# A change to a kernel

A Trainium2 kernel in Tile for eight cores. Each change is traced through the code before it is run; then its result is given, and at the end why.

## The inputs

From the reference program:

~~~python
D_MODEL = 1024
BATCH = 1
SEQ = 2048
DEPTH = 1
RMS_EPS = 1e-6
BRANCH_WIDTH = 512
N_BRANCH = 3
A_HEADS = 8
A_HEAD_DIM = 64
A_WIDTH = A_HEADS * A_HEAD_DIM
Q_BLOCK = 128
POOL_WINDOWS = (2, 4, 8, 16)
B_GROUPS = 4
B_GROUP_DIM = 128
B_WIDTH = B_GROUPS * B_GROUP_DIM
C_GROUPS = 4
C_GROUP_DIM = 128
C_WIDTH = C_GROUPS * C_GROUP_DIM
C_CHUNK = 128
OFF_Q = 0
OFF_K = OFF_Q + A_WIDTH
OFF_V = OFF_K + A_WIDTH
OFF_F = OFF_V + A_WIDTH
OFF_P = OFF_F + A_HEADS
OFF_U = OFF_P + B_WIDTH
OFF_SV = OFF_U + C_WIDTH
OFF_G = OFF_SV + C_WIDTH
D_IN = OFF_G + N_BRANCH * D_MODEL
N_EXPERT_GROUPS = 4
EXPERTS_PER_GROUP = 8
N_EXPERTS = N_EXPERT_GROUPS * EXPERTS_PER_GROUP
TOP_K = 2
D_EXPERT = 256
MOE_BLOCK = 256
kernel_name = 'hybrid_fox_pool_sgu_hiermoe'
_drawn_inputs = setup_float32
def setup_float32(seed: int = 0) -> dict:
    key = jax.random.key(0)
    ks = jax.random.split(key, 24)
    f32 = jnp.float32
    def nrm(k, shape, fan_in):
        return jax.random.normal(k, shape, f32) * (fan_in ** -0.5)
    def gain(k, shape):
        return 1.0 + 0.02 * jax.random.normal(k, shape, f32)
    return {
        'x': jax.random.normal(ks[0], (BATCH, SEQ, D_MODEL), f32),
        'g_mix': gain(ks[1], (DEPTH, D_MODEL)),
        'w_in': nrm(ks[2], (DEPTH, D_MODEL, D_IN), D_MODEL),
        'b_fgate': jax.random.uniform(ks[3], (DEPTH, A_HEADS), f32, 1.0, 5.0),
        'b_gate': 0.02 * jax.random.normal(ks[4], (DEPTH, N_BRANCH, D_MODEL), f32),
        'g_q': gain(ks[5], (DEPTH, A_HEAD_DIM)),
        'g_k': gain(ks[6], (DEPTH, A_HEAD_DIM)),
        'w_pool': nrm(ks[7], (DEPTH, B_GROUPS, B_GROUP_DIM, B_GROUP_DIM), B_GROUP_DIM),
        's_pool': gain(ks[8], (DEPTH, B_WIDTH)),
        'g_sgu': gain(ks[9], (DEPTH, C_WIDTH)),
        'w_sgu': nrm(ks[10], (DEPTH, C_GROUPS, C_CHUNK, C_CHUNK), C_CHUNK),
        'b_sgu': gain(ks[11], (DEPTH, C_GROUPS, C_CHUNK)),
        'w_branch': nrm(ks[12], (DEPTH, N_BRANCH, BRANCH_WIDTH, D_MODEL), BRANCH_WIDTH),
        'w_out': nrm(ks[13], (DEPTH, D_MODEL, D_MODEL), D_MODEL),
        'g_ffn': gain(ks[14], (DEPTH, D_MODEL)),
        'w_rg': nrm(ks[15], (DEPTH, D_MODEL, N_EXPERT_GROUPS), D_MODEL),
        'b_rg': 0.01 * jax.random.normal(ks[16], (DEPTH, N_EXPERT_GROUPS), f32),
        'w_re': nrm(ks[17], (DEPTH, D_MODEL, N_EXPERTS), D_MODEL),
        'b_re': 0.01 * jax.random.normal(ks[18], (DEPTH, N_EXPERTS), f32),
        'w1': nrm(ks[19], (DEPTH, N_EXPERTS, D_MODEL, D_EXPERT), D_MODEL),
        'w3': nrm(ks[20], (DEPTH, N_EXPERTS, D_MODEL, D_EXPERT), D_MODEL),
        'w2': nrm(ks[21], (DEPTH, N_EXPERTS, D_EXPERT, D_MODEL), D_EXPERT),
    }
def setup_float32(seed=0):
    import zlib
    import numpy as np
    out = dict(_drawn_inputs(seed))
    spreads = {}
    factors = {'b_gate': 4.178,
     'g_q': 8.0,
     'g_k': 8.0,
     's_pool': 13.511,
     'g_sgu': 24.88,
     'b_sgu': 17.294,
     'b_rg': 33.595,
     'b_re': 20.592,
     'g_ffn': 4.711}
    for name, (base, spread) in spreads.items():
        noise = np.random.default_rng([zlib.crc32(name.encode()), seed]).standard_normal(out[name].shape)
        drawn = base * np.exp(spread * noise) if base else spread * noise
        out[name] = __import__('jax').numpy.asarray(drawn.astype(out[name].dtype))
    for name, factor in factors.items():
        out[name] = (out[name] * factor).astype(out[name].dtype)
    return out
def setup_inputs():
    return {k: jnp.asarray(v).astype(jnp.bfloat16) for k, v in setup_float32(0).items()}
~~~

## The kernel

This version passes the check below.

~~~python
import numpy as np
import concourse.bass as bass
import concourse.tile as tile
from concourse import mybir
F32 = mybir.dt.float32
F16 = mybir.dt.float16
BF = mybir.dt.bfloat16
U32 = mybir.dt.uint32
ALU = mybir.AluOpType
ACT = mybir.ActivationFunctionType
AX = mybir.AxisListType
RG = [list(range(8))]
EPS = 1e-6
NEG = -60000.0
def input_shard_spec():
    return {}
def kernel(tc, ins, outs):
    nc = tc.nc
    out = outs[0]
    V, S, G, PE, SP = nc.vector, nc.scalar, nc.gpsimd, nc.tensor, nc.sync
    pid = SP.partition_id()
    corr = np.ones((8, 4, 16), np.float32)
    for g, w in enumerate((2, 4, 8, 16)):
        for t in range(16):
            corr[0, g, t] = w / min(t + 1, w)
    corr_d = nc.inline_tensor(corr.reshape(8, 64), name="corr_tab")
    hm = np.ones((8, 16, 1), np.float32)
    hm[0] = 0.0
    hm_d = nc.inline_tensor(hm, name="halo_tab")
    with (
        tc.tile_pool(name="per", bufs=1) as per,
        tc.tile_pool(name="wts", bufs=1) as wts,
        tc.tile_pool(name="ps", bufs=1, space=bass.MemoryType.PSUM) as ps,
        tc.tile_pool(name="dram", bufs=1, space=bass.MemoryType.DRAM) as dram,
    ):
        def pst(tag, shape=(128, 512), dt=F32, bufs=2):
            return ps.tile(list(shape), dt, name="ps" + tag, tag=tag, bufs=bufs)
        def psA(shape=(128, 512), dt=F32, name="psA"):
            psA.n += 1
            return pst("S1" if psA.n % 2 else "S2", shape, dt)
        psA.n = 0
        def psT(shape, dt=F16, name="psT"):
            return pst("F", shape, dt)
        def psO(shape=(128, 512), dt=F32, name="psO"):
            return pst("O", shape, dt)
        def wslot(shape, name):
            n = int(np.prod(shape[1:]))
            t = wts.tile([128, 8192], BF, name=name, tag="w", bufs=6)
            v = t[0:shape[0], 0:n]
            if len(shape) == 3:
                return v.rearrange("p (a b) -> p a b", a=shape[1])
            return v.rearrange("p (a b c) -> p a b c", a=shape[1], b=shape[2])
        ET = mybir.EngineType
        order = tc.manual_schedule(engines={ET.PE, ET.Activation, ET.DVE, ET.SP})
        order.__enter__()
        xa = per.tile([128, 2, 1024], BF, name="xa")
        xv = ins["x"][0, bass.ds(pid * 256, 256), :].rearrange("(p i) d -> p i d", i=2)
        gmix = per.tile([128, 1024], BF, name="gmix")
        xh = per.tile([16, 1024], BF, name="xh")
        SP.dma_start(xa[:, 0, :], xv[:, 0, :])
        SP.dma_start(gmix[:], ins["g_mix"][0:1, :].partition_broadcast(128))
        SP.dma_start(xa[:, 1, :], xv[:, 1, :])
        SP.dma_start(xh[:], ins["x"][0, bass.ds(((pid + 7) % 8) * 256 + 240, 16), :])
        hm_sb = per.tile([16, 1], F32, name="hm_sb")
        SP.dma_start(hm_sb[:], hm_d[bass.ds(pid, 1), :, :].rearrange("o p c -> (o p) c"))
        w_in = ins["w_in"]
        def wcols(c0, n):
            return w_in[0, :, c0:c0 + n].rearrange("(k p) c -> p k c", p=128)
        wqk = wslot([128, 8, 8, 128], "wqk")
        fr = tc.alloc_tile_pool(name="front", bufs=1)
        mi = tc.alloc_tile_pool(name="mid", bufs=1)
        sp_ = tc.alloc_tile_pool(name="stage", bufs=1)
        stg = sp_.tile([128, 2, 2, 8, 256], BF, name="stg")
        for hf in range(2):
            for wh in range(2):
                SP.dma_start(stg[:, hf, wh], wcols(wh * 512 + hf * 256, 256))
        rows = per.tile([32, 128], BF, name="rows")
        wf = per.tile([128, 8, 8], BF, name="wf")
        bfb = per.tile([128, 8], BF, name="bfb")
        gq = per.tile([128, 1], BF, name="gq")
        gk = per.tile([128, 1], BF, name="gk")
        with nc.allow_non_contiguous_dma(reason="small"):
            SP.dma_start(gq[0:64, :], ins["g_q"][0:1, :].rearrange("o d -> d o"))
            SP.dma_start(gk[0:64, :], ins["g_k"][0:1, :].rearrange("o d -> d o"))
            SP.dma_start(wf[:], wcols(1536, 8))
            SP.dma_start(bfb[:], ins["b_fgate"][0:1, :].partition_broadcast(128))
        wvp = wslot([128, 2, 8, 512], "wvp")
        SP.dma_start(wvp[:, 0], wcols(1024, 512))
        SP.dma_start(wvp[:, 1], wcols(1544, 512))
        SP.dma_start(rows[0:24, :], ins["b_gate"][0].rearrange("b (k d) -> (b k) d", d=128))
        SP.dma_start(rows[24:28, :], ins["s_pool"][0:1, :].rearrange("o (k d) -> (o k) d", d=128))
        wus = wslot([128, 2, 8, 512], "wus")
        SP.dma_start(wus[:, 0], wcols(2056, 512))
        SP.dma_start(wus[:, 1], wcols(2568, 512))
        wpool = per.tile([128, 4, 128], BF, name="wpool")
        SP.dma_start(wpool[:], ins["w_pool"][0].rearrange("g c d -> c g d"))
        wsgu = per.tile([128, 4, 128], BF, name="wsgu")
        SP.dma_start(wsgu[:], ins["w_sgu"][0].rearrange("g t s -> t g s"))
        gsgu = per.tile([128, 512], BF, name="gsgu")
        SP.dma_start(gsgu[:], ins["g_sgu"][0:1, :].partition_broadcast(128))
        bsg = per.tile([1, 4, 128], BF, name="bsg")
        SP.dma_start(bsg[:], ins["b_sgu"][0:1, :, :])
        corr_sb = per.tile([128, 64], F32, name="corr_sb")
        SP.dma_start(corr_sb[:], corr_d[bass.ds(pid, 1), :].partition_broadcast(128))
        S.preload_act_table_set("natural_log_exp_and_others")
        ones32 = per.tile([128, 128], F32, name="ones32")
        V.memset(ones32[:], 1.0)
        epst = per.tile([128, 1], F32, name="epst")
        V.memset(epst[:], EPS)
        warm = per.tile([128, 512], F16, name="warm")
        V.memset(warm[:], 0.0)
        id32 = per.tile([128, 128], F32, name="id32")
        G.affine_select(out=id32[:], in_=ones32[:], pattern=[[-1, 128]], compare_op=ALU.is_equal, fill=0.0, base=0, channel_multiplier=1)
        id16 = per.tile([128, 128], F16, name="id16")
        V.tensor_copy(id16[:], id32[:])
        idb = per.tile([128, 128], BF, name="idb")
        V.tensor_copy(idb[:], id32[:])
        bones = per.tile([128, 128], F16, name="bones")
        V.memset(bones[:], 0.0)
        V.memset(bones[0:64, 0:64], 1.0)
        V.memset(bones[64:128, 64:128], 1.0)
        nhalf = per.tile([128, 4], F32, name="nhalf")
        G.memset(nhalf[:], -0.5)
        ones16 = per.tile([128, 128], F16, name="ones16")
        V.memset(ones16[:], 1.0)
        onesb = per.tile([1, 128], BF, name="onesb")
        V.memset(onesb[:], 1.0)
        zero32 = per.tile([128, 128], F32, name="zero32")
        V.memset(zero32[:], 0.0)
        tri32 = per.tile([128, 128], F32, name="tri32")
        G.affine_select(out=tri32[:], in_=ones32[:], pattern=[[1, 128]], compare_op=ALU.is_ge, fill=0.0, base=0, channel_multiplier=-1)
        trib = per.tile([128, 128], BF, name="trib")
        G.affine_select(out=trib[:], in_=ones32[:], pattern=[[1, 128]], compare_op=ALU.is_ge, fill=0.0, base=0, channel_multiplier=-1)
        mqk = per.tile([128, 128], F16, name="mqk")
        G.affine_select(out=mqk[:], in_=zero32[:], pattern=[[-1, 128]], compare_op=ALU.is_ge, fill=NEG, base=0, channel_multiplier=1)
        mkq = per.tile([128, 128], F16, name="mkq")
        G.affine_select(out=mkq[:], in_=zero32[:], pattern=[[1, 128]], compare_op=ALU.is_ge, fill=NEG, base=0, channel_multiplier=-1)
        tris16 = per.tile([128, 128], F16, name="tris16")
        G.affine_select(out=tris16[:], in_=ones32[:], pattern=[[1, 128]], compare_op=ALU.is_gt, fill=0.0, base=0, channel_multiplier=-1)
        iota32 = per.tile([128, 128], mybir.dt.int32, name="iota32")
        G.iota(iota32[:], pattern=[[1, 128]], base=0, channel_multiplier=0)
        iota16 = per.tile([128, 128], F16, name="iota16")
        G.tensor_copy(iota16[:], iota32[:])
        tok32 = per.tile([128, 16], mybir.dt.int32, name="tok32")
        G.iota(tok32[:], pattern=[[128, 16]], base=1, channel_multiplier=1)
        tok16 = per.tile([128, 16], F16, name="tok16")
        G.tensor_copy(tok16[:], tok32[:])
        H2 = dram.tile([2048, 1024], F16, name="H2")
        Zs = [nc.dram_tensor("Z%d" % c, [2048, 512], F16) for c in range(2)]
        gate_d = dram.tile([128, 16], F16, name="gate_d")
        gffn = per.tile([128, 1024], BF, name="gffn")
        brt = per.tile([128, 36], BF, name="brt")
        x1 = per.tile([128, 2, 1024], F32, name="x1")
        w_r = per.tile([128, 8, 36], F32, name="w_r")
        w_rb = per.tile([128, 8, 36], BF, name="w_rb")
        qA = fr.tile([128, 2048], F16, name="qA")
        kA = fr.tile([128, 2048], F16, name="kA")
        G.memset(qA[64:128, :], 0.0)
        G.memset(qA[64:66, :], 1.0)
        G.memset(kA[64:128, :], 0.0)
        G.memset(kA[96:98, :], 1.0)
        ybT = fr.tile([128, 4, 256], F16, name="ybT")
        ycT = fr.tile([128, 4, 256], F16, name="ycT")
        hT = fr.tile([128, 8, 272], F16, name="hT")
        vR = fr.tile([128, 8, 2, 33], F32, name="vR")
        def keep_warm(n, tag="O"):
            for _ in range(n):
                z = pst(tag)
                PE.matmul(z[:], warm[:, 0:128], warm[:], start=True, stop=True)
        keep_warm(20)
        def rms_rows(xt, n, dst, gain, mask=None):
            sq = mi.tile([128, 1024], F32, name="sq", tag="sq", bufs=1)
            ss = mi.tile([128, 1], F32, name="ss", tag="ss", bufs=3)
            S.activation(sq[0:n, :], xt, ACT.Square, accum_out=ss[0:n, :])
            rs = mi.tile([128, 1], F32, name="rs", tag="rs", bufs=3)
            S.activation(rs[0:n, :], ss[0:n, :], ACT.Ln, scale=1.0 / 1024, bias=epst[0:n, :])
            S.activation(rs[0:n, :], rs[0:n, :], ACT.Exp, scale=-0.5)
            if mask is not None:
                V.tensor_tensor(rs[0:n, :], rs[0:n, :], mask, op=ALU.mult)
            V.scalar_tensor_tensor(dst, xt, rs[0:n, :], gain, op0=ALU.mult, op1=ALU.mult)
        for i in range(2):
            h = mi.tile([128, 1024], F16, name="h", tag="h", bufs=2)
            rms_rows(xa[:, i, :], 128, h[:], gmix[:])
            pt = psT([128, 8, 128])
            for k in range(8):
                PE.transpose(pt[:, k, :], h[:, k * 128:(k + 1) * 128], id16[:])
            keep_warm(10 if i == 0 else 6)
            (V.tensor_copy if i == 0 else S.copy)(hT[:, :, 16 + i:272:2], pt[:])
        for hf in range(2):
            for wh in range(2):
                V.tensor_copy(wqk[:, :, hf * 4:(hf + 1) * 4, wh * 64:(wh + 1) * 64], stg[:, hf, wh].rearrange("p k (h d) -> p k h d", h=4))
        sp_.release()
        gqk = mi.tile([128, 1], F32, name="gqk")
        G.memset(gqk[:], 1.0)
        gqt = mi.tile([128, 1], F32, name="gqt")
        V.tensor_tensor(gqt[0:64, :], gq[0:64, :], gk[0:64, :], op=ALU.mult)
        V.tensor_scalar(gqk[0:64, :], gqt[0:64, :], 0.125, None, op0=ALU.mult)
        qkT = mi.tile([128, 8, 256], F16, name="qkT")
        def qk_proj(hp):
            z = pst("S2" if hp < 2 else "S1", (128, 2, 256))
            for s in range(2):
                hd = hp * 2 + s
                for k in range(8):
                    PE.matmul(z[:, s, :], wqk[:, k, hd, :], hT[:, k, 16:272], start=(k == 0), stop=(k == 7))
            sq = mi.tile([128, 512], F16, name="sqq", tag="sqq", bufs=2)
            S.activation(sq[:], z[:].rearrange("p s t -> p (s t)"), ACT.Square, scale=0.125)
            return z, sq
        def qk_norm(hp, z, sq):
            ss = pst("O")
            PE.matmul(ss[:], bones[:], sq[:], start=True, stop=True)
            r = mi.tile([128, 512], F32, name="rqk", tag="rqk", bufs=2)
            S.activation(r[:], ss[:], ACT.Ln, bias=epst[:])
            S.activation(r[:], r[:], ACT.Exp, scale=-0.5)
            V.scalar_tensor_tensor(qkT[:, 2 * hp:2 * hp + 2, :].rearrange("p s t -> p (s t)"), z[:].rearrange("p s t -> p (s t)"), gqk[:], r[:], op0=ALU.mult, op1=ALU.mult)
        vx = mi.tile([128, 8, 2, 33], F32, name="vx")
        def v_proj(i):
            tsl = slice(16 + i * 128, 16 + (i + 1) * 128)
            z = psT([128, 512], F32)
            for k in range(8):
                PE.matmul(z[:], hT[:, k, tsl], wvp[:, 0, k, :], start=(k == 0), stop=(k == 7))
            V.tensor_copy(vx[:, :, i, 0:32].bitcast(F16), z[:].rearrange("p (h d) -> p h d", h=8))
        st = qk_proj(0)
        for hp in range(4):
            if hp < 3:
                nx = qk_proj(hp + 1)
            else:
                v_proj(0)
            qk_norm(hp, *st)
            st = nx
        zf = psO([128, 2, 8])
        for i in range(2):
            for k in range(8):
                PE.matmul(zf[:, i, :], hT[:, k, 16 + i * 128:16 + (i + 1) * 128], wf[:, k, :], start=(k == 0), stop=(k == 7))
        v_proj(1)
        fy = mi.tile([128, 2, 8], F32, name="fy")
        V.tensor_tensor(fy[:], zf[:], bfb[:].unsqueeze(1).to_broadcast([128, 2, 8]), op=ALU.add)
        fa = mi.tile([128, 2, 8], F32, name="fa")
        S.activation(fa[:], fy[:], ACT.Abs)
        S.activation(fa[:], fa[:], ACT.Exp, scale=-1.0)
        S.activation(fa[:], fa[:], ACT.Ln, bias=1.0)
        V.scalar_tensor_tensor(vx[:, :, :, 32].rearrange("p h i -> p i h"), fy[:], 0.0, fa[:], op0=ALU.min, op1=ALU.subtract)
        SP.dma_start(gate_d[0:1, 0:8], vx[0:1, 0, 0:2, 32].bitcast(F16) if False else vx[0:1, 0, 1, 29:33].bitcast(F16))
        with tc.collective(replica_groups=RG, shared_outs=[qA[0:64, :], kA[0:64, :], vR[:]], sems=2) as cc:
            cc.remote_dma_broadcast_einops(qA[0:64, :].rearrange("p (r t) -> p r t", r=8), qkT[0:64, :, :], remote_sem=cc.sems[0], rearrange="R p S t -> S p R t")
            cc.remote_dma_broadcast_einops(kA[0:64, :].rearrange("p (r t) -> p r t", r=8), qkT[64:128, :, :], remote_sem=cc.sems[0], rearrange="R p S t -> S p R t")
            cc.remote_dma_broadcast_einops(vR[:].rearrange("p r i d -> p r (i d)"), vx[:].rearrange("p r i d -> p r (i d)"), remote_sem=cc.sems[1], rearrange="R p S x -> S p R x")
            cc.wait_inc(cc.sems[0], 32, acquire=[qA[0:64, :], kA[0:64, :]])
            cc.wait_inc(cc.sems[1], 16, acquire=[vR[:]])
        wgb = wslot([128, 2, 8, 512], "wgb")
        wgc = wslot([128, 2, 8, 512], "wgc")
        wbc = wslot([128, 2, 4, 1024], "wbc")
        for c in range(2):
            SP.dma_start(wgb[:, c], wcols(3080 + (2 + c) * 512, 512))
            SP.dma_start(wgc[:, c], wcols(3080 + (4 + c) * 512, 512))
            for b in range(2):
                SP.dma_start(wbc[:, b, :, c * 512:(c + 1) * 512], ins["w_branch"][0, 1 + b, :, c * 512:(c + 1) * 512].rearrange("(k p) d -> p k d", p=128))
        hh_ = mi.tile([16, 1024], F16, name="hh_")
        rms_rows(xh[:], 16, hh_[:], gmix[0:16, :], mask=hm_sb[:])
        pt = psT([128, 8, 16])
        for k in range(8):
            PE.transpose(pt[:, k, :], hh_[:, k * 128:(k + 1) * 128], id16[0:16, 0:16])
        V.tensor_copy(hT[:, :, 0:16], pt[:])
        S.preload_act_table_set("gelu_apprx_tanh_and_others")
        wga = wslot([128, 2, 8, 512], "wga")
        for c in range(2):
            SP.dma_start(wga[:, c], wcols(3080 + c * 512, 512))
        mi.release()
        m2 = tc.alloc_tile_pool(name="mid2", bufs=1)
        ptv = psT([128, 32], BF)
        PE.transpose(ptv[:, 0:28], rows[0:28, :], idb[0:28, 0:28])
        bgh = fr.tile([128, 24], F32, name="bgh")
        V.tensor_scalar(bgh[:], ptv[:, 0:24], 0.5, None, op0=ALU.mult)
        spl = fr.tile([128, 4], F32, name="spl")
        V.tensor_copy(spl[:], ptv[:, 24:28])
        uT = m2.tile([128, 4, 256], F32, name="uT")
        for g in range(4):
            z = psA((128, 256))
            for k in range(8):
                PE.matmul(z[:], wus[:, 0, k, g * 128:(g + 1) * 128], hT[:, k, 16:272], start=(k == 0), stop=(k == 7))
            S.activation(uT[:, g, :], z[:], ACT.Gelu_apprx_tanh)
        vA = fr.tile([128, 16, 128], F16, name="vA")
        G.memset(vA[:, :, 64:128], 1.0)
        vR2 = vR[:].rearrange("p r i d -> p (r i) d")
        lf = fr.tile([128, 16], F32, name="lf")
        V.tensor_copy(lf[:], vR2[:, :, 32])
        lfs = fr.tile([128, 16], F32, name="lfs")
        V.tensor_tensor_scan(lfs[:], ones32[:, 0:16], lf[:], 0.0, op0=ALU.mult, op1=ALU.add)
        V.tensor_tensor(lfs[:], lfs[:], lf[:], op=ALU.subtract)
        cp = psO([128, 16])
        PE.matmul(cp[:], tri32[:], lf[:], start=True, stop=False)
        PE.matmul(cp[:], ones32[:], lfs[:], start=False, stop=True)
        ncs = fr.tile([128, 16], F32, name="ncs")
        V.tensor_scalar(ncs[:], cp[:], -1.0, None, op0=ALU.mult)
        chl = fr.tile([128, 16, 2], F16, name="chl")
        V.tensor_copy(chl[:, :, 0], ncs[:])
        V.tensor_tensor(chl[:, :, 1], ncs[:], chl[:, :, 0], op=ALU.subtract)
        V.tensor_copy(vA[:, :, 0:64], vR2[:, :, 0:32].bitcast(F16))
        pool16 = m2.tile([128, 4, 256], F16, name="pool16")
        wcT = m2.tile([128, 4, 128], BF, name="wcT")
        m3 = tc.alloc_tile_pool(name="mid3", bufs=1)
        pT = m3.tile([128, 4, 272], F32, name="pT")
        for g in range(4):
            z = psA((128, 272))
            for k in range(8):
                PE.matmul(z[:], wvp[:, 1, k, g * 128:(g + 1) * 128], hT[:, k, :], start=(k == 0), stop=(k == 7))
            V.tensor_copy(pT[:, g, :], z[:])
        for c in range(4):
            pc = pst("S1", (66, 512))
            for m in range(4):
                PE.matmul(pc[64:66, m * 128:(m + 1) * 128], chl[:, c * 4 + m, :], id16[:], start=True, stop=True)
            (S.copy if c % 2 else V.tensor_copy)(kA[64:66, c * 512:(c + 1) * 512], pc[64:66, :])
        wba = wslot([64, 8, 1024], "wba")
        SP.dma_start(wba[:], ins["w_branch"][0, 0].rearrange("(h p) d -> p h d", p=64))
        lv = []
        prev, g0 = pT, 0
        for lvl in range(4):
            st = 1 << lvl
            n = 4 - lvl
            cur = m3.tile([128, n, 272], F32, name="lv%d" % lvl)
            off = 0 if lvl == 0 else 1
            V.tensor_tensor(cur[:, :, 2 * st - 1:272], prev[:, off:, 2 * st - 1:272], prev[:, off:, st - 1:272 - st], op=ALU.add)
            lv.append(cur)
            prev = cur
        for g in range(4):
            V.tensor_tensor(lv[g][:, 0, 16:32], lv[g][:, 0, 16:32], corr_sb[:, g * 16:(g + 1) * 16], op=ALU.mult)
            V.scalar_tensor_tensor(pool16[:, g, :], lv[g][:, 0, 16:272], 1.0 / (2 << g), pT[:, g, 16:272], op0=ALU.mult, op1=ALU.subtract)
        ptw = psT([128, 4, 128], BF)
        for g in range(4):
            PE.transpose(ptw[:, g, :], wsgu[:, g, :], idb[:])
        V.tensor_tensor(wcT[:], ptw[:], trib[:].unsqueeze(1).to_broadcast([128, 4, 128]), op=ALU.mult)
        m3.release()
        def branch_ends():
            vv = m2.tile([128, 2, 512], F16, name="vv")
            for i in range(2):
                tsl = slice(16 + i * 128, 16 + (i + 1) * 128)
                z = pst("F")
                for k in range(8):
                    PE.matmul(z[:], hT[:, k, tsl], wus[:, 1, k, :], start=(k == 0), stop=(k == 7))
                    if k % 2 == 1:
                        yield
                sg = m2.tile([128, 512], F32, name="sg", tag="sg", bufs=2)
                S.activation(sg[:], z[:], ACT.Gelu_apprx_tanh)
                sq = m2.tile([128, 512], F32, name="sqv", tag="sqv", bufs=1)
                V.tensor_tensor(sq[:], sg[:], sg[:], op=ALU.mult)
                ss = m2.tile([128, 4], F32, name="ss4", tag="ss4", bufs=2)
                V.tensor_reduce(ss[:], sq[:].rearrange("p (h d) -> p h d", h=4), axis=AX.X, op=ALU.add)
                V.tensor_scalar(ss[:], ss[:], 1.0 / 128, EPS, op0=ALU.mult, op1=ALU.add)
                G.tensor_tensor(ss[:], ss[:], nhalf[:, 0:4], op=ALU.pow)
                for g in range(4):
                    gs = slice(g * 128, (g + 1) * 128)
                    V.scalar_tensor_tensor(vv[:, i, gs], sg[:, gs], ss[:, g:g + 1], gsgu[:, gs], op0=ALU.mult, op1=ALU.mult)
            S.preload_act_table_set("exp_and_others")
            for g in range(4):
                z = pst("F", (128, 256))
                PE.matmul(z[:], wpool[:, g, :], pool16[:, g, :], start=True, stop=True)
                S.activation(ybT[:, g, :], z[:], ACT.Copy, scale=spl[:, g:g + 1])
            for g in range(4):
                z = pst("F", (128, 256))
                for i in range(2):
                    zz = z[:, i * 128:(i + 1) * 128]
                    PE.matmul(zz, vv[:, i, g * 128:(g + 1) * 128], wcT[:, g, :], start=True, stop=False)
                    PE.matmul(zz, onesb[:], bsg[:, g, :], start=False, stop=True)
                V.tensor_tensor(ycT[:, g, :], uT[:, g, :], z[:], op=ALU.mult)
                yield
        la = tc.alloc_tile_pool(name="late", bufs=1)
        ga = la.tile([128, 8, 256], F32, name="ga")
        acc = la.tile([128, 8, 256], F32, name="acc")
        mT = la.tile([128, 8, 256], F16, name="mT")
        yT = la.tile([64, 2048], F16, name="yT")
        yaT = la.tile([64, 8, 256], F16, name="yaT")
        EW = []
        def filler():
            for d in range(8):
                ds = slice(d * 128, (d + 1) * 128)
                ms = slice((d % 4) * 128, (d % 4 + 1) * 128)
                z = pst("F", (128, 2, 256))
                gt = la.tile([128, 2, 256], F32, name="gt", tag="gt", bufs=2)
                for b, w in enumerate((wgb, wgc)):
                    for k in range(8):
                        PE.matmul(z[:, b, :], w[:, d // 4, k, ms], hT[:, k, 16:272], start=(k == 0), stop=(k == 7))
                        if k % 4 == 3:
                            yield
                    S.activation(gt[:, b, :], z[:, b, :], ACT.Tanh, scale=0.5, bias=bgh[:, 8 + 8 * b + d:9 + 8 * b + d])
                z = pst("F", (128, 2, 256))
                for b, y in enumerate((ybT, ycT)):
                    for k in range(4):
                        PE.matmul(z[:, b, :], wbc[:, b, k, ds], y[:, k, :], start=(k == 0), stop=(k == 3))
                    yield
                t2 = la.tile([128, 2, 256], F32, name="t2", tag="t2", bufs=2)
                V.scalar_tensor_tensor(t2[:], gt[:], 1.0, z[:], op0=ALU.add, op1=ALU.mult)
                G.tensor_tensor(acc[:, d, :], t2[:, 0, :], t2[:, 1, :], op=ALU.add)
            for e in range(2):
                t = wslot([128, 4, 8, 256], "e13_%d" % e)
                EW.append(t)
                for q in range(4):
                    src = ins["w3" if q % 2 else "w1"][0, bass.ds(pid + 8 * (e * 2 + q // 2), 1), :, :]
                    SP.dma_start(t[:, q], src.rearrange("o (k p) f -> p (o k) f", p=128))
            t = wslot([128, 4, 2, 1024], "e2")
            EW.append(t)
            for g in range(4):
                SP.dma_start(t[:, g], ins["w2"][0, bass.ds(pid + 8 * g, 1), :, :].rearrange("o (k p) f -> p (o k) f", p=128))
            for dp in range(4):
                z = pst("F", (128, 2, 256))
                for s in range(2):
                    d = dp * 2 + s
                    ms = slice((d % 4) * 128, (d % 4 + 1) * 128)
                    for k in range(8):
                        PE.matmul(z[:, s, :], wga[:, d // 4, k, ms], hT[:, k, 16:272], start=(k == 0), stop=(k == 7))
                        if k % 4 == 3:
                            yield
                    S.activation(ga[:, d, :], z[:, s, :], ACT.Tanh, scale=0.5, bias=bgh[:, d:d + 1])
        fill = filler()
        def pad(n):
            for _ in range(n):
                next(fill, None)
        nms = {}
        def pass1(c):
            nm = la.tile([128, 4], F32, name="nm", tag="nm", bufs=2)
            nms[c] = nm
            for m in range(4):
                i = c * 4 + m
                pm = la.tile([128, 4], F32, name="pm", tag="pm", bufs=4)
                for kc in range(c + 1):
                    diag = kc == c
                    w = (m + 1) * 128 if diag else 512
                    s = pst("S1")
                    PE.matmul(s[:, 0:w], qA[:, i * 128:(i + 1) * 128], kA[:, kc * 512:kc * 512 + w], start=True, stop=True)
                    if diag:
                        PE.matmul(s[:, m * 128:w], id16[:], mqk[:], start=False, stop=True, skip_group_check=True)
                    V.tensor_reduce(pm[:, kc:kc + 1], s[:, 0:w], axis=AX.X, op=ALU.max)
                    yield
                V.tensor_reduce(nm[:, m:m + 1], pm[:, 0:c + 1], axis=AX.X, op=ALU.max, negate=True)
        def pass1_end(c):
            nm = nms[c]
            nhl = la.tile([128, 4, 2], F16, name="nhl", tag="nhl", bufs=2)
            V.tensor_copy(nhl[:, :, 0], nm[:])
            V.tensor_tensor(nhl[:, :, 1], nm[:], nhl[:, :, 0], op=ALU.subtract)
            pad(3)
            pc = pst("S1", (98, 512))
            for m in range(4):
                PE.matmul(pc[96:98, m * 128:(m + 1) * 128], nhl[:, m, :], id16[:], start=True, stop=True, tile_position=(0, 96))
            V.tensor_copy(qA[96:98, c * 512:(c + 1) * 512], pc[96:98, :])
        os_ = {}
        def score(c, j):
            m0 = max(0, j - 4 * c) * 128
            s = pst("S2")
            PE.matmul(s[:, m0:512], kA[:, j * 128:(j + 1) * 128], qA[:, c * 512 + m0:(c + 1) * 512], start=True, stop=True)
            if j >= 4 * c:
                PE.matmul(s[:, m0:m0 + 128], id16[:], mkq[:], start=False, stop=True, skip_group_check=True)
            p = la.tile([128, 512], F16, name="p", tag="p", bufs=3)
            S.activation(p[:, m0:512], s[:, m0:512], ACT.Exp)
            return c, j, m0, p
        def pv(c, j, m0, p):
            if j == 0:
                os_[c] = psO()
            o = os_[c]
            PE.matmul(o[:, m0:512], vA[:, j, :], p[:, m0:512], start=(j == 0), stop=(j >= 4 * c), skip_group_check=(j > 4 * c))
            if j == 4 * c + 3:
                sr = la.tile([128, 512], F32, name="sr", tag="sr", bufs=1)
                V.tensor_copy(sr[64:65, :], o[64:65, :])
                pad(2)
                zt_ = pst("F", (128, 4))
                for m in range(4):
                    PE.matmul(zt_[:, m:m + 1], sr[64:65, m * 128:(m + 1) * 128], ones32[64:65, 0:1], start=True, stop=True)
                rc = la.tile([128, 4], F32, name="rc", tag="rc", bufs=2)
                V.reciprocal(rc[:], zt_[:])
                pad(1)
                zr = pst("F", (64, 512))
                for m in range(4):
                    PE.matmul(zr[:, m * 128:(m + 1) * 128], rc[:, m:m + 1].to_broadcast([128, 64]), id32[:], start=True, stop=True)
                rb = sr[0:64, :]
                S.copy(rb, zr[:])
                V.tensor_tensor(yT[:, c * 512:(c + 1) * 512], o[0:64, :], rb, op=ALU.mult)
        be = branch_ends()
        for _ in pass1(0):
            next(be, None)
            next(be, None)
        for _ in be:
            pass
        wo = wslot([128, 2, 8, 512], "wo")
        for c in range(2):
            SP.dma_start(wo[:, c], ins["w_out"][0, :, c * 512:(c + 1) * 512].rearrange("(k p) c -> p k c", p=128))
        for c in range(2):
            SP.dma_start(Zs[c][:, :].rearrange("(a p) d -> p a d", p=128), warm[:].unsqueeze(1).to_broadcast([128, 16, 512]))
        SP.dma_start(gffn[:], ins["g_ffn"][0:1, :].partition_broadcast(128))
        with nc.allow_non_contiguous_dma(reason="small"):
            SP.dma_start(w_rb[:, :, 0:4], ins["w_rg"][0].rearrange("(k p) c -> p k c", p=128))
            SP.dma_start(w_rb[:, :, 4:36], ins["w_re"][0].rearrange("(k p) c -> p k c", p=128))
        G.tensor_copy(w_r[:], w_rb[:])
        SP.dma_start(brt[:, 0:4], ins["b_rg"][0:1, :].partition_broadcast(128))
        SP.dma_start(brt[:, 4:36], ins["b_re"][0:1, :].partition_broadcast(128))
        pass1_end(0)
        pend = []
        for c in range(4):
            nxt = pass1(c + 1) if c < 3 else iter(())
            for j in range(4 * c + 4):
                pend.append(score(c, j))
                if len(pend) > 2:
                    pv(*pend.pop(0))
                for _ in range(2):
                    next(nxt, None)
                pad(1 if c < 3 or j % 3 == 0 else 0)
            for _ in nxt:
                pass
            if c < 3:
                pass1_end(c + 1)
        while pend:
            pv(*pend.pop(0))
            pad(2)
        with tc.collective(replica_groups=RG, shared_outs=[yaT[:]], sems=1) as cc:
            cc.remote_dma_broadcast_einops(yaT[:], yT[:].rearrange("p (s t) -> p s t", s=8), remote_sem=cc.sems[0], rearrange="R p S t -> S p R t")
            cc.wait_inc(cc.sems[0], 16, acquire=[yaT[:]])
        for _ in fill:
            pass
        for d in range(8):
            ds = slice(d * 128, (d + 1) * 128)
            z0 = psA((128, 256))
            for k in range(8):
                PE.matmul(z0[:], wba[:, k, ds], yaT[:, k, :], start=(k == 0), stop=(k == 7))
            t2 = la.tile([128, 256], F32, name="t3", tag="t3", bufs=2)
            V.scalar_tensor_tensor(t2[:], ga[:, d, :], 1.0, z0[:], op0=ALU.add, op1=ALU.mult)
            V.tensor_tensor(mT[:, d, :], acc[:, d, :], t2[:], op=ALU.add)
        hbuf = wslot([128, 2, 4096], "hbuf").rearrange("p a b -> p (a b)")
        h2 = hbuf[:, 0:4096].bitcast(F32).rearrange("p (i d) -> p i d", i=2)
        h16 = hbuf[:, 4096:6144].bitcast(F16).rearrange("p (i d) -> p i d", i=2)
        hst = hbuf[:, 7168:7232].bitcast(F32)
        rs2 = []
        def rms2(i):
            ss = hst[:, 4 * i:4 * i + 2]
            for c in range(2):
                S.activation(hbuf[:, 6144:6656], x1[:, i, c * 512:(c + 1) * 512], ACT.Square, accum_out=ss[:, c:c + 1])
            rs = hst[:, 4 * i + 2:4 * i + 3]
            V.tensor_tensor(rs[:], ss[:, 0:1], ss[:, 1:2], op=ALU.add)
            V.tensor_scalar(rs[:], rs[:], 1.0 / 1024, EPS, op0=ALU.mult, op1=ALU.add)
            G.tensor_tensor(rs[:], rs[:], nhalf[:, 0:1], op=ALU.pow)
            rs2.append(rs)
        for i in range(2):
            for c in range(2):
                z = psA()
                for k in range(8):
                    PE.matmul(z[:], mT[:, k, i:256:2], wo[:, c, k, :], start=(k == 0), stop=(k == 7))
                cs = slice(c * 512, (c + 1) * 512)
                V.scalar_tensor_tensor(x1[:, i, cs], z[:], 0.5, xa[:, i, cs], op0=ALU.mult, op1=ALU.add)
            rms2(i)
            for c in range(2):
                cs = slice(c * 512, (c + 1) * 512)
                V.scalar_tensor_tensor(h2[:, i, cs], x1[:, i, cs], rs2[i][:], gffn[:, cs], op0=ALU.mult, op1=ALU.mult)
                G.tensor_copy(h16[:, i, cs], h2[:, i, cs])
        la.release()
        m2.release()
        fr.release()
        mo = tc.alloc_tile_pool(name="moe", bufs=1)
        w1 = [EW[g // 2][:, 2 * (g % 2)] for g in range(4)]
        w3 = [EW[g // 2][:, 2 * (g % 2) + 1] for g in range(4)]
        w2 = [EW[2][:, g] for g in range(4)]
        GT = mo.tile([32, 256], F32, name="GT")
        GR = mo.tile([4, 8, 256], F32, name="GR")
        with tc.collective(replica_groups=RG, shared_outs=[H2[:], GR[:]], sems=3) as cc:
            for i in range(2):
                cc.remote_dma_broadcast_einops(H2[:].rearrange("(r p i) d -> i r p d", r=8, i=2)[i], h16[:, i, :], remote_sem=cc.sems[i], repeat="R p x -> S R p x")
            lgp = psO([128, 2, 36])
            for i in range(2):
                hl = mo.tile([128, 2, 8, 128], F16, name="hl", tag="hl", bufs=2)
                for q in range(2):
                    pt = pst("F", (128, 4, 128))
                    for k in range(4):
                        kk = q * 4 + k
                        PE.transpose(pt[:, k, :], h2[:, i, kk * 128:(kk + 1) * 128], id32[:])
                    S.copy(hl[:, 0, q * 4:(q + 1) * 4, :], pt[:])
                    V.tensor_tensor(hl[:, 1, q * 4:(q + 1) * 4, :], pt[:], hl[:, 0, q * 4:(q + 1) * 4, :], op=ALU.subtract)
                for k in range(8):
                    for q in range(2):
                        PE.matmul(lgp[:, i, :], hl[:, q, k, :], w_rb[:, k, :], start=(k == 0 and q == 0), stop=(k == 7 and q == 1))
            lg = mo.tile([128, 2, 36], F32, name="lg")
            V.tensor_tensor(lg[:], lgp[:], brt[:].unsqueeze(1).to_broadcast([128, 2, 36]), op=ALU.add)
            mx = mo.tile([128, 2], F32, name="mx")
            V.tensor_reduce(mx[:], lg[:, :, 0:4], axis=AX.X, op=ALU.max)
            lgc = mo.tile([128, 2, 4], F32, name="lgc")
            V.tensor_tensor(lgc[:], lg[:, :, 0:4], mx[:].unsqueeze(2).to_broadcast([128, 2, 4]), op=ALU.subtract)
            eg = mo.tile([128, 2, 4], F32, name="eg")
            S.activation(eg[:], lgc[:], ACT.Exp)
            pen = mo.tile([128, 2, 4], F32, name="pen")
            V.tensor_scalar(pen[:], lgc[:], 0.0, None, op0=ALU.is_ge)
            V.tensor_scalar(pen[:], pen[:], 1.0, 1e30, op0=ALU.subtract, op1=ALU.mult)
            le = mo.tile([128, 2, 4, 8], F32, name="le")
            V.tensor_tensor(le[:], lg[:, :, 4:36].rearrange("p i (g e) -> p i g e", g=4), pen[:].unsqueeze(3).to_broadcast([128, 2, 4, 8]), op=ALU.add)
            top = mo.tile([128, 2, 8], F32, name="top")
            for i in range(2):
                V.max(top[:, i, :], le[:, i].rearrange("p g e -> p (g e)"))
            lec = mo.tile([128, 2, 32], F32, name="lec")
            V.tensor_tensor(lec[:], le[:].rearrange("p i g e -> p i (g e)"), top[:, :, 0:1].to_broadcast([128, 2, 32]), op=ALU.subtract)
            ex = mo.tile([128, 2, 32], F32, name="ex")
            S.activation(ex[:], lec[:], ACT.Exp)
            d2 = mo.tile([128, 2, 1], F32, name="d2")
            V.tensor_tensor(d2[:], top[:, :, 1:2], top[:, :, 0:1], op=ALU.subtract)
            e2 = mo.tile([128, 2, 1], F32, name="e2")
            S.activation(e2[:], d2[:], ACT.Exp)
            sg = mo.tile([128, 2], F32, name="sgm")
            V.tensor_reduce(sg[:], eg[:], axis=AX.X, op=ALU.add)
            msk = mo.tile([128, 2, 32], F32, name="msk")
            V.tensor_tensor(msk[:], le[:].rearrange("p i g e -> p i (g e)"), top[:, :, 1:2].to_broadcast([128, 2, 32]), op=ALU.is_ge)
            V.tensor_tensor(msk[:], msk[:], ex[:], op=ALU.mult)
            V.scalar_tensor_tensor(e2[:, :, 0], e2[:, :, 0], 1.0, sg[:], op0=ALU.add, op1=ALU.mult)
            V.reciprocal(e2[:], e2[:])
            gw = mo.tile([128, 2, 8, 4], F32, name="gw")
            V.tensor_tensor(gw[:].rearrange("p i e g -> p i g e"), msk[:].rearrange("p i (g e) -> p i g e", g=4), e2[:].unsqueeze(3).to_broadcast([128, 2, 4, 8]), op=ALU.mult)
            pg = psO([32, 2, 128])
            for i in range(2):
                PE.transpose(pg[:, i, :], gw[:, i].rearrange("p e g -> p (e g)"), id32[:])
            V.tensor_copy(GT[:].rearrange("c (p i) -> c i p", i=2), pg[:])
            cc.remote_dma_broadcast_einops(GR[:], GT[:], remote_sem=cc.sems[2], rearrange="R (S g) t -> S g R t")
            cc.wait_inc(cc.sems[2], 16, acquire=[GR[:]])
            for i in range(2):
                cc.wait_inc(cc.sems[i], 16, acquire=[H2[:]])
        S.preload_act_table_set("silu_and_others")
        GRf = GR[:].rearrange("g r t -> g (r t)")
        pg4 = psO([128, 16, 4])
        for j in range(16):
            PE.transpose(pg4[:, j, :], GRf[:, j * 128:(j + 1) * 128], id32[0:4, 0:4])
        G4 = mo.tile([128, 4, 16], F32, name="G4")
        V.tensor_copy(G4[:], pg4[:].rearrange("p j g -> p g j"))
        m16 = mo.tile([128, 4, 16], F16, name="m16")
        V.tensor_scalar(m16[:], G4[:], 0.0, None, op0=ALU.is_gt)
        run = mo.tile([128, 4, 16], F16, name="run")
        for e in range(4):
            V.tensor_tensor_scan(run[:, e, :], ones16[:, 0:16], m16[:, e, :], 0.0, op0=ALU.mult, op1=ALU.add)
        V.tensor_tensor(run[:], run[:], m16[:], op=ALU.subtract)
        m16f = m16[:].rearrange("p g j -> p (g j)")
        pp = psO([128, 64])
        PE.matmul(pp[:], tris16[:], m16f, start=True, stop=False)
        PE.matmul(pp[:], ones16[:], run[:].rearrange("p g j -> p (g j)"), start=False, stop=True)
        posm = mo.tile([128, 64], F32, name="posm")
        V.scalar_tensor_tensor(posm[:], pp[:], 1.0, m16f, op0=ALU.add, op1=ALU.mult)
        V.tensor_scalar(posm[:], posm[:], 1.0, None, op0=ALU.subtract)
        keep_warm(10, "F")
        v3 = mo.tile([128, 4, 16, 3], F16, name="v3")
        V.tensor_copy(v3[:, :, :, 0], tok16[:].unsqueeze(1).to_broadcast([128, 4, 16]))
        V.tensor_copy(v3[:, :, :, 1], G4[:])
        V.tensor_tensor(v3[:, :, :, 2], G4[:], v3[:, :, :, 1], op=ALU.subtract)
        def expert_rounds(first):
            b1 = mo.tile([128, 4, 16], F16, name="b1", tag="b1", bufs=1)
            b1f = b1[:].rearrange("p g j -> p (g j)")
            V.tensor_scalar(b1f, posm[:], 128.0, None, op0=ALU.is_ge)
            lo = mo.tile([128, 4, 16], F16, name="lo", tag="lo", bufs=1)
            V.scalar_tensor_tensor(lo[:].rearrange("p g j -> p (g j)"), b1f, -128.0, posm[:], op0=ALU.mult, op1=ALU.add)
            rhs = mo.tile([128, 4, 16, 2, 3], F16, name="rhs", tag="rhs", bufs=1)
            b1b = b1[:].unsqueeze(3).to_broadcast([128, 4, 16, 3])
            V.tensor_tensor(rhs[:, :, :, 1, :], v3[:], b1b, op=ALU.mult)
            V.tensor_tensor(rhs[:, :, :, 0, :], v3[:], rhs[:, :, :, 1, :], op=ALU.subtract)
            info = psO([128, 4, 6])
            xgs, gates, sidx, hhs = [], [], [], []
            def find(e):
                oh = mo.tile([128, 16, 128], F16, name="oh", tag="oh", bufs=2)
                V.tensor_tensor(oh[:], iota16[:].unsqueeze(1).to_broadcast([128, 16, 128]), lo[:, e, :].unsqueeze(2).to_broadcast([128, 16, 128]), op=ALU.is_equal)
                for j in range(16):
                    PE.matmul(info[:, e, :], oh[:, j, :], rhs[:, e, j].rearrange("p b v -> p (b v)"), start=(j == 0), stop=(j == 15))
                iv = info[:, e, :].rearrange("p (b v) -> p b v", b=2)
                gi = mo.tile([128, 2], U32, name="gi", tag="gi", bufs=4)
                V.tensor_scalar(gi[:], iv[:, :, 0], -1.0, 0.0, op0=ALU.add, op1=ALU.max)
                for b in range(2):
                    xg = mo.tile([128, 1024], F16, name="xg", tag="xg", bufs=7)
                    G.indirect_dma_start(out=xg[:], out_offset=None, in_=H2[:], in_offset=bass.IndirectOffsetOnAxis(ap=gi[:, b:b + 1], axis=0))
                    xgs.append(xg)
                em = mo.tile([128, 2], F32, name="em", tag="em", bufs=2)
                V.tensor_scalar(em[:], iv[:, :, 0], 0.5, 4096.0, op0=ALU.is_lt, op1=ALU.mult)
                si = mo.tile([128, 2], U32, name="si", tag="si", bufs=4)
                V.scalar_tensor_tensor(si[:], iv[:, :, 0], -1.0, em[:], op0=ALU.add, op1=ALU.add)
                sidx.append(si)
                gl = mo.tile([128, 2], F32, name="gl", tag="gl", bufs=2)
                V.tensor_copy(gl[:], iv[:, :, 2])
                ga_ = mo.tile([128, 2], F32, name="ga_", tag="ga_", bufs=4)
                V.tensor_tensor(ga_[:], iv[:, :, 1], gl[:], op=ALU.add)
                gates.append(ga_)
            def load_xT(e):
                xT = mo.tile([128, 8, 256], F16, name="xT", tag="xT", bufs=2)
                for b in range(2):
                    pt = psT([128, 8, 128])
                    for k in range(8):
                        PE.transpose(pt[:, k, :], xgs[e * 2 + b][:, k * 128:(k + 1) * 128], id16[:])
                    (S.copy if b == 0 else V.tensor_copy)(xT[:, :, b * 128:(b + 1) * 128], pt[:])
                return xT
            def up(e, xT):
                za = pst("S1", (128, 2, 256))
                zb = pst("S2", (128, 2, 256))
                for zz, w in ((za, w1[e]), (zb, w3[e])):
                    for f in range(2):
                        for k in range(8):
                            PE.matmul(zz[:, f, :], w[:, k, f * 128:(f + 1) * 128], xT[:, k, :], start=(k == 0), stop=(k == 7))
                sa = mo.tile([128, 2, 256], F32, name="sa", tag="sa", bufs=1)
                S.activation(sa[:], za[:], ACT.Silu)
                hh = mo.tile([128, 2, 256], F16, name="hh", tag="hh", bufs=4)
                V.tensor_tensor(hh[:], sa[:], zb[:], op=ALU.mult)
                hhs.append(hh)
            def down(e, c, views):
                for b in range(2):
                    q = e * 2 + b
                    zy = psO()
                    for k in range(2):
                        PE.matmul(zy[:], hhs[e][:, k, b * 128:(b + 1) * 128], w2[e][:, k, c * 512:(c + 1) * 512], start=(k == 0), stop=(k == 1))
                    ys = mo.tile([128, 512], F16, name="ys", tag="ys", bufs=4)
                    if b == 0:
                        S.activation(ys[:], zy[:], ACT.Copy, scale=gates[e][:, b:b + 1])
                    else:
                        V.tensor_scalar(ys[:], zy[:], gates[e][:, b:b + 1], None, op0=ALU.mult)
                    ins_ = G.indirect_dma_start(out=Zs[c][:, :], out_offset=bass.IndirectOffsetOnAxis(ap=sidx[e][:, b:b + 1], axis=0), in_=ys[:], in_offset=None, oob_is_err=False)
                    for o_ in views:
                        tc.declare_no_dep(ins_.ins, o_, reason="disjoint rows")
                    views.append(ins_.ins)
            vw = [[], []]
            find(0)
            keep_warm(6 if first else 0, "F")
            find(1)
            keep_warm(6 if first else 0, "F")
            find(2)
            xT = load_xT(0)
            for e in range(4):
                up(e, xT)
                if e == 0:
                    find(3)
                if e < 3:
                    xT = load_xT(e + 1)
                if e > 0:
                    down(e - 1, 0, vw[0])
                    down(e - 1, 1, vw[1])
            for c in range(2):
                down(3, c, vw[c])
        expert_rounds(True)
        keep_warm(48, "F")
        zr = [wslot([128, 8, 1024], "zr%d" % c).bitcast(F16) for c in range(2)]
        with tc.collective(replica_groups=RG, shared_ins=[Zs[c][:, :] for c in range(2)], shared_outs=zr, sems=2) as cc:
            for c in range(2):
                cc.remote_dma_broadcast_einops(zr[c], Zs[c][:, :].rearrange("(q i) d -> q (i d)", i=2), remote_sem=cc.sems[c], rearrange="R (S p) x -> S p R x")
            for c in range(2):
                cc.wait_inc(cc.sems[c], 16, acquire=[zr[c]])
        ob = [mo.tile([128, 2, 512], BF, name="ob%d" % c) for c in range(2)]
        fins = [wslot([128, 8, 1024], "fin%d" % c) for c in range(2)]
        for c in range(2):
            for i in range(2):
                z = psA()
                for r in range(8):
                    PE.matmul(z[:], id16[:], zr[c][:, r, i * 512:(i + 1) * 512], start=(r == 0), stop=(r == 7))
                V.tensor_tensor(ob[c][:, i, :], x1[:, i, c * 512:(c + 1) * 512], z[:], op=ALU.add)
        with tc.collective(replica_groups=RG, shared_outs=fins, sems=2) as cc:
            for c in range(2):
                cc.remote_dma_broadcast_einops(fins[c], ob[c][:].rearrange("p i d -> p (i d)"), remote_sem=cc.sems[c], repeat="R p f -> S p R f")
            for c in range(2):
                cc.wait_inc(cc.sems[c], 16, acquire=[fins[c]])
        for c in range(2):
            for i in range(2):
                SP.dma_start(out[0].rearrange("(r p i) (c d) -> c i p r d", r=8, i=2, c=2)[c, i], fins[c].rearrange("p r (i d) -> p i r d", i=2)[:, i])
        order.__exit__(None, None, None)
        mo.release()
~~~

## The check

Each version is built for the chip and then run in the instruction-level simulator with its race detector on. The run must end, and the outputs must be finite and agree with the reference within bounds. A version can fail by a data race, a semaphore race, a deadlock, NaN or inf, wrong values, a read of memory that it has not written, or a refusal by the build. The simulator fills memory that was never written with NaN and refuses most reads of bytes that still belong to an earlier tile. Tile gives a tile its slot at its first write; tiles of one tag take their slots in the order in which the code first writes them, while other ready work may be reordered; a deadlock over slots is found when the kernel is built.

## Change 1, to the kernel above

~~~diff
--- before.py
+++ after.py
@@ -2,6 +2,8 @@
 import concourse.bass as bass
 import concourse.tile as tile
 from concourse import mybir
+from concourse.kernels.custom_comms.operand import get_peer_info
+from concourse.libnrt import PhysicalAddress, logical_to_physical_core_id
 F32 = mybir.dt.float32
 F16 = mybir.dt.float16
 BF = mybir.dt.bfloat16
@@ -742,9 +744,14 @@
                 V.tensor_tensor(ob[c][:, i, :], x1[:, i, c * 512:(c + 1) * 512], z[:], op=ALU.add)
         with tc.collective(replica_groups=RG, shared_outs=fins, sems=2) as cc:
             for c in range(2):
-                cc.remote_dma_broadcast_einops(fins[c], ob[c][:].rearrange("p i d -> p (i d)"), remote_sem=cc.sems[c], repeat="R p f -> S p R f")
-            for c in range(2):
-                cc.wait_inc(cc.sems[c], 16, acquire=[fins[c]])
+                for arm in tc.SwitchCoreId([ET.Pool]):
+                    me = arm.logical % 8
+                    phys = [PhysicalAddress.from_phys(logical_to_physical_core_id(arm.logical - me + r, arm.node_id_4, trn_type="TRN2")) for r in range(8)]
+                    hop = get_peer_info(arm.pa, phys[0])
+                    cc.remote_dma(fins[c][:, me, :], ob[c][:].rearrange("p i d -> p (i d)"), remote_sem=cc.sems[c], pid=hop.peer_pid, routing_id=hop.peer_routing_id, dma_engine_mask=hop.peer_dma_mask)
+                    if me == 0:
+                        arrivals = sum(bin(get_peer_info(p, phys[0]).peer_dma_mask).count("1") for p in phys)
+                        cc.wait_inc(cc.sems[c], arrivals, acquire=[fins[c]])
         for c in range(2):
             for i in range(2):
                 SP.dma_start(out[0].rearrange("(r p i) (c d) -> c i p r d", r=8, i=2, c=2)[c, i], fins[c].rearrange("p r (i d) -> p i r d", i=2)[:, i])
~~~

### Trace

1. The diff, in order.
 - Hunk 1 imports `get_peer_info`, `PhysicalAddress` and `logical_to_physical_core_id`. It touches no memory.
 - Hunk 2 sits inside the last collective (`shared_outs=fins, sems=2`). It removes two `remote_dma_broadcast_einops` calls and two `wait_inc(cc.sems[c], 16, acquire=[fins[c]])` calls.
 - In their place, per `c`, it puts a `SwitchCoreId([ET.Pool])` with one arm per core. Each arm issues one `remote_dma` from `ob[c]` into `fins[c][:, me, :]` at `phys[0]`. The arm with `me == 0` alone adds a `wait_inc`.
 - `fins`, of tag "w", is unchanged, and so are the output DMAs on SP.

2. Shapes and legality.
 - `ob[c]` is [128, 2, 512] BF, and `rearrange("p i d -> p (i d)")` gives [128, 1024].
 - `fins[c]` comes from `wslot([128, 8, 1024], ...)`, so `fins[c][:, me, :]` is [128, 1024]. For `me` = 0 it covers elements 0 to 1023, for 3 it covers 3072 to 4095, and for 7 it covers 7168 to 8191 of 8192.
 - Both ends are bf16 in SBUF, so there is no cast and no PSUM operand. Dim 0 steps partitions on both sides. Sizes and memories fit.
 - How `SwitchCoreId` and `get_peer_info` are built is not in the printed lines. Nothing printed shows a refusal.

3. Who sends where?
 - `me = arm.logical % 8`, and `arm.logical - me + r` names the eight cores of the group. `phys[0]` is the group's core 0, and `hop = get_peer_info(arm.pa, phys[0])` makes that core the peer in every arm.
 - Core 0 sends its block to itself at index 0. Core 4 sends to core 0 at index 4. Core 7 sends to core 0 at index 7.
 - The eight destinations on core 0 are disjoint, so the senders do not overwrite one another. The old form, `repeat="R p f -> S p R f"`, delivered every sender's block to every receiver. The new form delivers to one receiver.

4. Can core 0's wait be met, and only by complete data?
 - The removed wait asked for 16 from eight senders, which is 2 per sender.
 - The new `arrivals` sums the set bits of `peer_dma_mask` over the eight senders toward `phys[0]`. With two engines per hop that would be 8 * 2 = 16, agreeing with the old constant. The mask values are not printed, so this sum stays conditional.
 - `cc.sems[0]` counts only the `c` = 0 transfers and `cc.sems[1]` only the `c` = 1 transfers, so one half's increments cannot meet the other half's wait. The Trainium skill's DMA page says an intermediate count does not tell which bytes have landed. A total over all senders is the kind of count that page asks for.

5. Does the new order inside the loop deadlock?
 - On core 0 Pool the order is send `c` = 0, wait on `sems[0]`, send `c` = 1, wait on `sems[1]`. Its own `c` = 0 send precedes its first wait.
 - On cores 1 to 7 the arms hold sends and no waits, so those cores do not need core 0 to pass its wait before sending `c` = 0 or `c` = 1. No cycle appears in the printed lines.

6. Is the source ready?
 - `ob[c][:, i, :]` is written by `V.tensor_tensor` for `i` = 0 and 1, ahead of the collective, and is read under the same name by `remote_dma`. These are tracked tile accesses, and both halves of each `ob[c]` are written before the send. That read is covered on all eight cores.

7. Who writes `fins` before the output reads it? The final loop runs on every core, outside any arm: `SP.dma_start(out[0].rearrange(...)[c, i], fins[c].rearrange("p r (i d) -> p i r d", i=2)[:, i])`. For `c` = 0, `i` = 0 it reads, in each partition, eight runs of 512 bf16, one per `r`. The four trips together read all 8192 elements of both `fins` tiles.
 - Core 0: blocks `r` = 0 to 7 are written by the eight arms, and `wait_inc` acquires `fins[c]`. The read is covered.
 - Core 3: its arm writes `fins[c][:, 3, :]`, but at `phys[0]`, not locally. No arm on any core has core 3 as its peer. None of the 8192 elements of its local `fins[0]` is written.
 - Core 7: the same, for both halves.

8. Could something else have filled those bytes on cores 1 to 7?
 - `fins` is allocated by `wslot` just before the last reduction. No line except the collective writes under that name.
 - The pool has six slots of tag "w". By then earlier tiles such as the weights, `hbuf` and `zr` have used them, so the bytes hold another tile's data. The sum written by `V.tensor_tensor` goes to `ob`, not to `fins`.
 - `shared_outs=fins` declares the destination to the collective. It supplies no data. So no data reaches these buffers on seven cores.

9. Is the read skipped or guarded there? The output loop has no test on `pid` and no `SwitchCoreId`. It issues the same four DMAs on all cores. The acquire that once stood before it on every core now exists only in the `me == 0` arm. Cores 1 to 7 therefore neither wait nor receive. They read bytes that still belong to an earlier tile, which the check refuses.

10. Weighing. Steps 2 to 6 close for core 0, with the arrival count resting on an unprinted mask. Steps 7 to 9 leave a certain fault on every schedule: seven cores read two whole `fins` tiles that nobody wrote there. Wrong numbers in those cores' `out` would be a later consequence of the same read, and the simulator's refusal of such a read should come first. The remaining route to a pass is that the simulator admits the stale slot on those cores and only core 0's output is compared, which no printed line shows. The forecast is a refused read on cores 1 to 7.

Verdict before the run: it reads memory that it has not written, or goes out of bounds (chance of passing: 13 in 100).

### Result

The version read memory that it had not written, or went out of bounds.

~~~text
concourse.bass_interp.WorkerFailure: Worker process crashed during simulation: 2 (exit code 1), 3 (exit code 1), 4 (exit code 1), 5 (exit code 1), 6 (exit code 1), 7 (exit code 1), 8 (exit code 1)
Worker 2 raised RuntimeError: Attempt to read data for sbuf tensor fin0_2610 (id: 304) accessed memory that's potentially conflicting with
- wga_528 (line 50, id: 84)
- hbuf_1731 (line 50, id: 213)
~~~

## Why change 1 failed

Another version passed the same check. Against the failing version:

~~~diff
--- before.py
+++ after.py
@@ -737,6 +737,8 @@
         ob = [mo.tile([128, 2, 512], BF, name="ob%d" % c) for c in range(2)]
         fins = [wslot([128, 8, 1024], "fin%d" % c) for c in range(2)]
         for c in range(2):
+            V.memset(fins[c].rearrange("p r x -> p (r x)"), 0.0)
+        for c in range(2):
             for i in range(2):
                 z = psA()
                 for r in range(8):
~~~

In each arm the peer is `phys[0]`, so `cc.remote_dma(fins[c][:, me, :], ...)` fills all eight blocks of `fins[c]` on core 0 and none on the other seven. `wslot` writes nothing, and `shared_outs=fins` supplies no data. The closing `SP.dma_start(out[0]..., fins[c]...)` lies outside the arms and runs on all eight cores. After the join it waits for the largest announced count, which the join pads on the other arms (a settled fact), so it goes ahead there without data.

The message fits: Workers 2 to 8 crash and Worker 1 is not listed, so the numbering likely starts at 1. Worker 2's `fin0_2610` lies on bytes of `wga_528` and `hbuf_1731`, earlier tiles of tag "w". The deciding rule, refusal of bytes that still belong to an earlier tile, comes from the check's text and the message.

The repair's `V.memset(fins[c].rearrange("p r x -> p (r x)"), 0.0)` makes each core's `fins` its own; on core 0 the pushes then overwrite it. It silences the refusal rather than delivering the result: seven cores output zeros. Since that passed, the check likely reads only core 0's output. By the code a chip would copy stale bytes of earlier tiles (for `fin0`, those of `hbuf` and `wga`) into seven outputs and leave core 0's alone; not run.

The trace in hindsight. Steps 7 and 8 decided it: every core reads `fins`, only core 0's is written.

Step 5 is false in "send `c` = 0, wait on `sems[0]`, send `c` = 1": without `block_collective=True`, `wait_inc` executes nothing and holds no engine, so on core 0 Pool has no wait for the `c` = 0 arrivals between the sends. Its finding of no cycle stands.

Step 9 is false in "neither wait nor receive": after the join their reads of `fins[c]` wait for the largest count, padded up on their arms. They receive nothing, as stated.

Step 4's two engines per hop rests on unprinted masks. Step 10's doubt whether the simulator admits the stale slot is settled: it refuses. That core 0 alone is compared is likely, given the version with the memset.

To carry over. When a push to all cores becomes a push to one core, check every read of the destination that still runs on all cores: who writes those bytes locally, since a count padded at the join brings no data.
